# A change to a kernel

A Trainium2 kernel in raw Bass. Each change is traced through the code before it is run; then its result is given, and at the end why.

## The inputs

From the reference program:

~~~python
D_MODEL = 1024
BATCH = 1
SEQ = 256
DEPTH = 1
N_ATTN_HEADS = 8
SUB_HEAD_DIM = 64
V_HEAD_DIM = 2 * SUB_HEAD_DIM
ATTN_WIDTH = N_ATTN_HEADS * V_HEAD_DIM
ROPE_THETA = 10000.0
Q_BLOCK = 128
LAMBDA_BASE = 0.8
LAMBDA_AMP = 0.6
LAMBDA_RATE = 0.3
LRU_WIDTH = 1024
LRU_BLOCKS = 8
LRU_BLOCK_DIM = LRU_WIDTH // LRU_BLOCKS
CONV_WIDTH = 4
CONV_PAD_LEFT = (CONV_WIDTH - 1) // 2
CONV_PAD_RIGHT = CONV_WIDTH - 1 - CONV_PAD_LEFT
LRU_C = 8.0
N_DIRECTIONS = 2
N_GATED_BRANCHES = 2
PROJ_WIDTH = 3 * ATTN_WIDTH + 2 * LRU_WIDTH + N_GATED_BRANCHES * D_MODEL
SPLIT_POINTS = (ATTN_WIDTH, 2 * ATTN_WIDTH, 3 * ATTN_WIDTH,
                3 * ATTN_WIDTH + LRU_WIDTH, 3 * ATTN_WIDTH + 2 * LRU_WIDTH)
N_GROUPS = 4
EXPERTS_PER_GROUP = 4
N_EXPERTS = N_GROUPS * EXPERTS_PER_GROUP
TOP_K_IN_GROUP = 2
EXPERT_HIDDEN = 512
TOKEN_BLOCK = 128
RMS_EPS = 1e-6
DEPTH_2 = 2
HEAD_DIM = 64
N_HEADS = 4
BRANCH_WIDTH = N_HEADS * HEAD_DIM
N_BRANCHES = 4
MLA_Q_RANK = 192
MLA_V_DIM = 64
def setup_inputs(seed=0):
    out = dict(first_inputs(seed))
    for name, value in second_inputs(seed + 1).items():
        if name != "x":
            out[name + "_2"] = value
    return out
def setup_inputs(seed=0):
    import zlib
    import numpy as np
    out = dict(_drawn_inputs(seed))
    spreads = {}
    factors = {'q_norm_gain': 4.316,
     'k_norm_gain': 2.798,
     'lambda_k2': 5.161,
     'lru_ba': 8.0,
     'lru_bi': 5.261,
     'b_group_router': 4.428,
     'b_expert_router': 3.267,
     'mla_q_norm_2': 8.0,
     'mla_kv_norm_2': 8.0,
     'nsa_pos_2': 4.771,
     'nsa_b1_2': 8.0,
     'nsa_b2_2': 8.0,
     'b_merge_2': 8.0}
    for name, (base, spread) in spreads.items():
        noise = np.random.default_rng([zlib.crc32(name.encode()), seed]).standard_normal(out[name].shape)
        drawn = base * np.exp(spread * noise) if base else spread * noise
        out[name] = __import__('jax').numpy.asarray(drawn.astype(out[name].dtype))
    for name, factor in factors.items():
        out[name] = (out[name] * factor).astype(out[name].dtype)
    return out
~~~

## The kernel

This version passes the check below. Parts that the changes do not touch are left out, as marked.

~~~python
import math
from contextlib import ExitStack
import numpy as np
import concourse.bass as bass
from concourse import mybir
P = 128
SEQ = 256
NT = SEQ // P
D = 1024
NC = D // P
PROJ = 7168
HEADS = 8
# ... lines 13 to 32 left out
SLOT = 2048
DENSE, SPARSE, MEDIUM = 3, 12, 4
# ... lines 35 to 60 left out
    def __init__(self, eng, sem, base=0):
        self.eng, self.sem, self.base, self.n = eng, sem, base, 0
    def done(self, instruction):
        instruction.then_inc(self.sem, 1)
        self.n += 1
        return instruction
# ... lines 67 to 69 left out
def two_blocks(nc, w, out, dbg=None):
# ... lines 71 to 73 left out
    with ctx:
        def sb(name, shape, dt=f32):
            return ctx.enter_context(nc.sbuf_tensor(name, shape, dt))
        def sem(name):
            return ctx.enter_context(nc.semaphore(name))
# ... lines 79 to 88 left out
        x_tm = sb("x_tokens", [P, NT, D])
# ... lines 90 to 97 left out
        with ExitStack() as overlay:
# ... lines 99 to 103 left out
            picked = [[over(f"picked_{half}{b}", SLOT)[:, :].rearrange("p (c t) -> p c t", c=NC)
                       for half in ("high", "low")] for b in range(2)]
        with ExitStack() as overlay:
            over("moe_scratch_again", 7 * SLOT, f32)
            pair_rows = over("pair_rows", 2 * SLOT, f32)[:, :].rearrange("p (t z n) -> p t z n", t=NT, z=2)
        pairs = nc.dram_tensor("pairs", (2 * SEQ, D), f32, kind="Internal").ap()
# ... lines 110 to 136 left out
        block_free = [sem(f"block_free{p}") for p in range(2)]
# ... lines 138 to 188 left out
        prep_dve = sem("prepared_dve")
        gates_ready = sem("branch_gates")
        bias_halved = sem("merge_bias_halved")
        l_scores = sem("l_scores")
        l_logs = sem("l_logs")
        l_shift = sem("l_shift")
        l_exp = sem("l_exp")
        l_turned = sem("l_turned")
        l_copied = sem("l_copied")
        l_pv = sem("l_pv")
        l_out = sem("l_out")
        out_ready, stored = sem("out_ready"), sem("stored")
        hid_hi = sem("hidden_high")
        up_rows = sem("first_up_rows")
        hid_rows = sem("first_hidden_rows")
        hid_lo = sem("hidden_low")
        counting = sem("count_constants")
        xn_split = sem("xn_split")
        chosen = sem("experts_chosen")
        counted = sem("places_counted")
        ordered = sem("experts_ordered")
        one_hot = sem("one_hot")
        gathered = sem("gathered")
        picked_hi = sem("picked_high")
        picked_lo = sem("picked_low")
        place_mm = sem("place_products")
        placed = sem("places_ready")
        s_silu = sem("sparse_silu")
        s_hid = sem("sparse_hidden")
        s_turn = sem("sparse_turned")
        s_hi = sem("sparse_hidden_high")
        s_lo = sem("sparse_hidden_low")
        s_out = sem("sparse_out")
# ... lines 222 to 228 stand in the diff
        def matrix(m, order, n_last=512):
            for j in order:
                n = n_last if j == order[-1] else 512
                for h in range(2):
                    tiles.append((k_major(m, 512 * h, 512 * j, n), n))
        T_IN = 0
        w_in = w["w_in"][0]
        matrix(w_in, [6, 7, 8, 9, 0, 1, 2, 3, 4, 5, 10, 11, 12, 13])
        T_LRUO = len(tiles)
        matrix(w["w_lru_o"][0], [0, 1])
        T_ATTNO = len(tiles)
        matrix(w["w_attn_o"][0], [0, 1])
        T_OUT = len(tiles)
        OUT_ORDER = [(0, 0), (1, 0), (0, 1), (1, 1)]
        tiles += [(k_major(w["w_out"][0], 512 * h, 512 * j), 512) for j, h in OUT_ORDER]
        T_MOE = len(tiles)
        tiles += [(None, 512)] * (6 * EXPERTS)
        T_LAYERS = len(tiles)
        COLUMN_BLOCKS = [0, 1, 5, 6, 4, 2, 3]
        for j in COLUMN_BLOCKS:
            tiles += [(None, min(512, PROJ2 - 512 * j))] * 2
        tiles += [(None, 512)] * 28
        def raw_slot(i):
            n = i - SMALL_AT[0]
            return n % (RAW_SLOTS + len(MORE_RAW)) if 0 <= n < T_LAYERS - 4 - SMALL_AT[0] else i % RAW_SLOTS
        def earlier_in_slot(i):
            return [n for n in range(i) if raw_slot(n) == raw_slot(i)]
        def raw_tile(i, n=512):
            at = raw_slot(i)
            return raw[:, at, 0:4 * n] if at < RAW_SLOTS else slot(MORE_RAW[at - RAW_SLOTS])[:, 0:4 * n]
        def raw_landed(eng, i, r=0):
            eng.wait_ge(raw_ready[raw_slot(i)], 16 * (len(earlier_in_slot(i)) + 1) + r * (16 // RAW_SLOTS))
# ... lines 261 to 309 left out
        def low(dve, i, r=0, parts=(0, 1)):
            n = tiles[i][1]
            for part in parts:
                cols = slice(2 * n * part, 2 * n * part + 2 * n)
                dve.wait_ge(hi_ready, split_halves(i, r) + part + 1)
                dve.tensor_tensor(lo_tile(i)[:, half_at(part, n)], raw_tile(i, n)[:, cols],
                                  hi_tile(i)[:, half_at(part, n)].bitcast(f32), ALU.subtract).then_inc(lo_ready, 1)
        def block_read(eng, g):
            eng.wait_ge(block_free[g % 2], g // 2 + 1)
# ... lines 319 to 324 left out
        def norm_act(act, k, t):
            nc.scalar.activation(tm(5)[:, t, :], x_tm[:, t, :], ACT.Square, accum_out=n_ss[:, t:t + 1])\
# ... lines 327 to 334 left out
        def norm_dve(dve, k, t):
            scale_dve(dve, k, t)
            dve.tensor_scalar(xn[:, t, :], x_tm[:, t, :], n_rs[:, t:t + 1], None, ALU.mult).then_inc(src_ready, 1)
# ... lines 338 to 399 left out
        def block_start(pe, g, rb=0):
            if g >= 2:
                pe.wait_ge(block_free[g % 2], g // 2 + rb)
# ... lines 403 to 463 left out
        def rows_out(j, t):
            return bank(2 * j + t), x_tm[:, t, 512 * j:512 * j + 512]
# ... lines 466 to 517 left out
        def free_both(dve, count):
            dve.wait_ge(x_rows, count)
            for p in range(2):
                dve.nop().then_inc(block_free[p], 1)
# ... lines 522 to 620 left out
        def first_act(act):
# ... lines 622 to 634 left out
            def read_block(g):
                act.wait_ge(tile_used, halves_of(2 * g + 2))
                src = pair(g)
                if g < 2:
                    nc.scalar.activation(slot(0)[:, g * 1024:(g + 1) * 1024], src, ACT.Copy)\
                        .then_inc(block_free[g % 2], 1)
                elif g < 4:
                    nc.scalar.activation(slot(1)[:, (g - 2) * 1024:(g - 1) * 1024], src, ACT.Gelu_apprx_tanh)\
                        .then_inc(block_free[g % 2], 1)
                elif g < 10:
# ... lines 645 to 648 left out
                    nc.scalar.activation(dst[:, :, n:n + 512], src.rearrange("p (t n) -> p t n", t=NT), ACT.Copy)\
                        .then_inc(block_free[g % 2], 1)
                else:
# ... lines 652 to 658 left out
                    last.then_inc(block_free[g % 2], 1)
# ... lines 660 to 771 left out
        def first_dve(dve):
# ... lines 773 to 777 left out
            def lows(n):
                for _ in range(n):
                    low(dve, half[0] // 2, parts=(half[0] % 2,))
# ... lines 781 to 1000 left out
        def gate_product(dve, g):
# ... lines 1002 to 1004 left out
            if g < 16:
                block_read(dve, 12 + g % 2)
                dve.scalar_tensor_tensor(m, slot(9)[:, n:n + 1024], 1.0, pair(g), ALU.add, ALU.mult)\
                    .then_inc(block_free[g % 2], 1)
            else:
                t = slot(7)[:, n:n + 1024]
                dve.scalar_tensor_tensor(t, slot(8)[:, n:n + 1024], 1.0, pair(g), ALU.add, ALU.mult)\
                    .then_inc(block_free[g % 2], 1)
                block_read(dve, g)
                dve.tensor_tensor(m, m, t, ALU.add).then_inc(merged_ready, 1)
        M0, B0 = T_MOE, T_MOE // 2
# ... lines 1016 to 1025 left out
            if len(dims) == 1:
                return a
            names = "abcd"[:len(dims)]
            return a.rearrange(f"p ({' '.join(names)}) -> p {' '.join(names)}", **dict(zip(names, dims)))
        g_dif, g_exp = scratch(2, 4), scratch(2, 4)
        e_dif, e_exp = scratch(2), scratch(2)
        w_top = [scratch(2), scratch(2)]
        cs = slot(1)[:, 0:NT * EXPERTS]
        cs_rank = slot(1)[:, 32:32 + NT * EXPERTS].rearrange("p (t r) -> p t r", t=NT)
        place_rank = slot(1)[:, 64:64 + NT * EXPERTS].rearrange("p (t r) -> p t r", t=NT)
        second_rank = slot(1)[:, 96:96 + NT * EXPERTS].rearrange("p (t r) -> p t r", t=NT)
        along, across = slot(1)[:, 128:256], slot(1)[:, 256:257]
        tie_row, row_of = slot(1)[:, 257:273], slot(1)[:, 273:275]
        half_row = slot(1)[:, 275:276]
        silu_n, hid_n, hidT_n = (slot(1)[:, a:a + 256] for a in (512, 768, 1024))
        picked_plain = [fm(7), fm(8)]
        below, ones = mid_hi[:, 6, 0:P], mid_hi[:, 6, P:2 * P]
        sel_r = mid_lo[:, 6, 0:NT * EXPERTS].rearrange("p (t e) -> p t e", t=NT)
        rows_r = mid_lo[:, 6, 32:32 + 2 * NT * EXPERTS].rearrange("p (t r z) -> p t r z", t=NT, z=2)
        one_hots = [m[:, 4:6, :] for m in (mid_hi, mid_lo)]
        y_stage = [tm(11)[:, b, :] for b in range(2)]
        def gate_at(i):
            return M0 + 6 if i == 0 else M0 + 4 + 6 * i if i < MEDIUM else SMALL_AT[i - MEDIUM]
        def up_at(i):
            return gate_at(i) + 2
        def down_at(i):
            if i < MEDIUM:
                return M0 + 14 + 6 * i if i < MEDIUM - 1 else M0 + 30
            j = i - MEDIUM
            return SMALL_AT[j] + 6 - j % 2
        def group_of(i):
            return i // 2 if i < MEDIUM else 2 + (i - MEDIUM) // 4
        def slots_of(i):
# ... lines 1059 to 1071 stand in the diff
            for k in (0, 2):
                half_ready(pe, i, k)
            for s in range(4):
                for k in range(4):
                    for q, (a, b) in enumerate(passes(act_hi, act_lo, i)):
                        last = pe.matmul(pair(g)[:, s * SEQ:(s + 1) * SEQ], b[:, k * 512 + s * P:k * 512 + (s + 1) * P],
                                         a[:, 4 + k, :], start=False, stop=(k == 3 and q == 2), skip_group_check=True)
                if s == 1:
                    last.then_inc(up_rows, 1)
            last.then_inc(tile_used, 2)
        def down_tile(pe, i, g, c0=0, halves=False, k0=0, k1=4):
            if k0 == 0:
                block_start(pe, g)
            for k in range(k0, k1):
                if halves and k % 2 == 0:
                    pe.wait_ge(hid_lo, k // 2 + 1)
                half_ready(pe, i, k)
                for t in range(NT):
                    for q, (a, b) in enumerate(passes(mid_hi, mid_lo, i)):
                        last = pe.matmul(pair(g)[:, t * 512:(t + 1) * 512], a[:, c0 + k, t * P:(t + 1) * P],
                                         b[:, k * 512:(k + 1) * 512], start=(k == 0 and q == 0),
                                         stop=(k == 3 and q == 2))
                half_used(last, k)
        def item_tile(pe, i, out, k0, a_hi, a_lo, cols, first, final):
            for k in range(4):
                half_ready(pe, i, k)
                for q, (a, b) in enumerate(passes(a_hi, a_lo, i)):
                    last = pe.matmul(out, a[:, k0 + k, cols], b[:, k * 512:(k + 1) * 512],
                                     start=(first and k == 0 and q == 0), stop=(final and k == 3 and q == 2))
                half_used(last, k)
        def small_tile(pe, i, out, stationary, first, final):
            raw_landed(pe, i)
            for k in range(4):
# ... lines 1105 to 1142 left out
        def gather_chunk(pe, q, c):
# ... lines 1144 to 1159 left out
            if c == 3:
                for i in members(q):
                    n = slots_of(i).stop - slots_of(i).start
                    for at in range(0, P, n):
                        for t in range(NT):
                            last = pe.matmul(bank(7)[at:at + n, 64 + 2 * i:66 + 2 * i],
                                             one_hots[q % 2][:, t, slots_of(i)].bitcast(f32),
                                             rows_r[:, t, DENSE + i, :].bitcast(f32), start=(t == 0), stop=(t == 1),
# ... lines 1168 to 1226 left out
        def item_down(pe, i):
            pe.wait_ge(s_lo, i + 1)
            for n in range(2):
                if i:
                    pe.wait_ge(s_out, 2 * i - 1 + n)
                else:
                    pe.wait_ge(block_free[1], DB_DOWN[0] // 2 + 1)
                item_tile(pe, down_at(i) + n, bank(2 + n), 0, mid_hi, mid_lo, slice(0, P), True, True)
        def moe_pe(pe):
            def dense_tile(d, part, h, k0=0, k1=4):
                if part == "d":
                    if h == 0 and k0 == 0:
                        pe.wait_ge(hid_lo, d + 2)
                    return down_tile(pe, D_DOWN[d][h], DB_DOWN[d] + h, hidden_at(d), k0=k0, k1=k1)
                if (d, part, h, k0) == (1, "u", 0, 0):
                    pe.wait_ge(s_out, 2 * MEDIUM)
                i, g = (D_GATE[d][h], DB_GATE[d]) if part == "g" else (D_UP[d][h], DB_UP[d])
                feature_tile(pe, i, g, h, act_hi, act_lo, k0=k0, k1=k1)
            for t in range(NT):
                turn_late_pe(pe, 2, xn, t)
            first_routed_tile(pe, M0, B0, 2)
            second_routed_tile(pe, M0 + 1, B0)
            count_places(pe)
            feature_tile(pe, M0 + 2, B0 + 1, 0, act_hi, act_lo)
            up_tile_by_rows(pe, M0 + 3, B0 + 1)
            down_tile(pe, D_DOWN[0][0], DB_DOWN[0], halves=True)
            for c in range(2):
                gather_chunk(pe, 0, c)
            down_tile(pe, D_DOWN[0][1], DB_DOWN[0] + 1)
            for c in range(2, 4):
                gather_chunk(pe, 0, c)
            for i in range(MEDIUM):
# ... lines 1259 to 1262 left out
                if i == 0:
                    pe.wait_ge(block_free[0], DB_DOWN[0] // 2 + 1)
                else:
                    pe.wait_ge(s_silu, i)
                item_tile(pe, gate_at(i), bank(0), 0, *picked[q % 2], cols, True, False)
                if after:
                    gather_chunk(pe, after, 0)
                if i:
                    turn_hidden(pe, i - 1)
                if i % 2 == 0:
                    pe.wait_ge(picked_lo, 4 * q + 4)
                item_tile(pe, gate_at(i) + 1, bank(0), 4, *picked[q % 2], cols, False, True)
                if after:
                    gather_chunk(pe, after, 1)
                if i:
                    pe.wait_ge(s_hid, i)
                item_tile(pe, up_at(i), bank(1), 0, *picked[q % 2], cols, True, False)
                if after:
                    gather_chunk(pe, after, 2)
                item_tile(pe, up_at(i) + 1, bank(1), 4, *picked[q % 2], cols, False, True)
                if after:
                    gather_chunk(pe, after, 3)
                if i:
                    item_down(pe, i - 1)
            pe.wait_ge(s_silu, MEDIUM)
            pe.wait_ge(s_hid, MEDIUM)
            dense_tile(1, "g", 0)
            turn_hidden(pe, MEDIUM - 1)
            dense_tile(1, "g", 1)
            item_down(pe, MEDIUM - 1)
            for i in range(MEDIUM, SPARSE):
                beside, *more = AMID_TILES[i - MEDIUM]
                small_gate_up(pe, i)
                dense_tile(*beside, 0, 2)
                turn_small(pe, i)
                dense_tile(*beside, 2, 4)
                for tile in more:
# ... lines 1300 to 1306 stand in the diff
                    last = token_rows(pe, D_DOWN[DENSE][n], DB_DOWN[DENSE] + n, 0, t, mid_hi, mid_lo, halves=1,
                                      c0=hidden_at(DENSE))
                if t == 0:
                    last.then_inc(out_rows, 1)
        def dense_silu(act, d):
            g = DB_GATE[d]
            act.wait_ge(tile_used, halves_of(D_GATE[d][1] + 1))
            if d == 1:
                act.wait_ge(s_hid, MEDIUM)
            elif d:
                act.wait_ge(hid_lo, d + 1)
            nc.scalar.activation(silu_g, pair(g), ACT.Silu).then_inc(block_free[g % 2], 1)
        def dense_high(act, d):
            g = DB_UP[d]
            act.wait_ge(block_free[g % 2], g // 2 + 1)
            c0 = hidden_at(d)
            nc.scalar.activation(mid_hi[:, c0:c0 + 4, :], hid.rearrange("p (k t) -> p k t", k=4), ACT.Copy)\
                .then_inc(hid_hi, 1)
        def first_hidden_high(act, half):
            if half:
                act.wait_ge(block_free[DB_UP[0] % 2], DB_UP[0] // 2 + 1)
            else:
                act.wait_ge(hid_rows, 1)
            rows = slice(2 * half, 2 * half + 2)
            nc.scalar.activation(mid_hi[:, rows, :], hid.rearrange("p (k t) -> p k t", k=4)[:, rows, :], ACT.Copy)\
                .then_inc(hid_hi, 1)
        def pick_high(act, n):
            q, c = n // 4, n % 4
            to = picked[q][0] if q < 2 else picked_plain[q - 2]
            act.wait_ge(gathered, n + 1)
            for f in range(2):
                last = nc.scalar.activation(to[:, 2 * c + f, :], bank(5 + n % 2)[:, f * SEQ:(f + 1) * SEQ],
                                            ACT.Copy, scale=G2(2 * c + f))
# ... lines 1340 to 1369 left out
        def moe_act(act):
            roots_ready(act)
            for t in range(NT):
                act.wait_ge(x_rows, 1 + t)
                norm_act(act, 1, t)
                if t == 0:
                    high(act, M0)
            high(act, M0 + 1)
# ... lines 1378 to 1380 left out
            high(act, M0 + 2)
            act.wait_ge(src_ready, 6)
            nc.scalar.activation(xn_hi, xn, ACT.Copy).then_inc(xn_split, 1)
            for n in range(6):
# ... lines 1385 to 1387 left out
                high(act, M0 + n + 3)
# ... lines 1389 to 1401 left out
                    pick_high(act, 3)
            for i in range(MEDIUM):
                after = (1, None, 2, 3)[i]
                for n in range(6 if i else 4):
                    high(act, gate_at(i) + n + 3)
                    if after and n < 4:
                        pick_high(act, 4 * after + n)
                    if n == 1 and i:
                        item_high(act, i - 1)
                    if n == 2:
                        item_silu(act, i)
                    if n >= 4:
                        item_out(act, i - 1, n - 4)
            high(act, M0 + 31)
            item_high(act, MEDIUM - 1)
            dense_silu(act, 1)
            for n in range(2):
                item_out(act, MEDIUM - 1, n)
            for i in range(MEDIUM, SPARSE):
                beside, *more = AMID_TILES[i - MEDIUM]
                high(act, DENSE_AT[beside])
                small_silu(act, i)
                for tile in more:
                    high(act, DENSE_AT[tile])
                if i == SPARSE - 1:
                    high(act, M0 + 92)
                small_turned(act, i)
                for d, part, h in (beside, *more):
                    if (part, h) == ("g", 1):
                        dense_silu(act, d)
                    if (part, h) == ("u", 1):
                        dense_high(act, d)
# ... lines 1434 to 1440 stand in the diff
            dve.wait_ge(block_free[g_gate % 2], g_gate // 2 + 1)
            if d == 1:
                dve.wait_ge(s_turn, MEDIUM)
            dve.tensor_tensor(hid, pair(g), silu_g, ALU.mult).then_inc(block_free[g % 2], 1)
            dve.wait_ge(hid_hi, d + 2)
            c0 = hidden_at(d)
            dve.tensor_tensor(mid_lo[:, c0:c0 + 4, :], hid.rearrange("p (k t) -> p k t", k=4),
                              mid_hi[:, c0:c0 + 4, :].bitcast(f32), ALU.subtract).then_inc(hid_lo, 1)
        def first_hidden(dve, half):
            g, cols = DB_UP[0], slice(512 * half, 512 * half + 512)
            if half:
                dve.wait_ge(tile_used, halves_of(D_UP[0][1] + 1))
            else:
                dve.wait_ge(up_rows, 1)
                dve.wait_ge(block_free[DB_GATE[0] % 2], DB_GATE[0] // 2 + 1)
            dve.tensor_tensor(hid[:, cols], pair(g)[:, cols], silu_g[:, cols], ALU.mult)\
                .then_inc(*((block_free[g % 2], 1) if half else (hid_rows, 1)))
        def first_hidden_low(dve, half):
            dve.wait_ge(hid_hi, half + 1)
            rows = slice(2 * half, 2 * half + 2)
            dve.tensor_tensor(mid_lo[:, rows, :], hid.rearrange("p (k t) -> p k t", k=4)[:, rows, :],
                              mid_hi[:, rows, :].bitcast(f32), ALU.subtract).then_inc(hid_lo, 1)
        def dense_add(dve, d, n, before):
            g = DB_DOWN[d] + n
            dve.wait_ge(tile_used, halves_of(D_DOWN[d][n] + 1))
            dve.wait_ge(block_free[before % 2], before // 2 + 1)
            for t in range(NT):
                xs = x_tm[:, t, 512 * n:512 * n + 512]
                c = cs[:, t * EXPERTS:t * EXPERTS + 1] if d == 0 else cs_rank[:, t, d - 1:d]
                last = dve.scalar_tensor_tensor(xs, pair(g)[:, t * 512:(t + 1) * 512], c, xs, ALU.mult, ALU.add)
            last.then_inc(block_free[g % 2], 1)
        def first_match(dve, own, values, best, out4):
# ... lines 1473 to 1521 left out
        def weigh(dve, own, g_one, one1, one2):
# ... lines 1523 to 1527 left out
            w1, w2 = w_top
# ... lines 1529 to 1544 left out
        def order_experts(dve, own):
            E = EXPERTS
# ... lines 1547 to 1549 left out
            wide = scratch(2, E, E)
# ... lines 1551 to 1569 left out
            return place, is_rank, wide
        def by_rank(dve, own, is_rank, wide, out, values):
            E = EXPERTS
            own.done(dve.tensor_tensor(wide, is_rank.unsqueeze(1).broadcast_to([P, NT, E, E]),
                                       values.unsqueeze(2).broadcast_to([P, NT, E, E]), ALU.mult))
            own.wait()
            own.done(dve.tensor_reduce(out, wide, AX.X, ALU.add))
            own.wait()
        def pair_rows_of(dve, own, is_rank, wide, second):
            by_rank(dve, own, is_rank, wide, second_rank, second.rearrange("p t g e -> p t (g e)"))
# ... lines 1580 to 1582 left out
        def pick_tokens(dve, q):
            if q >= 2:
                dve.wait_ge(place_mm, q - 1)
            for t in range(NT):
                for i in members(q):
                    cols = slots_of(i)
                    last = dve.tensor_scalar(one_hots[q % 2][:, t, cols], along[:, 0:cols.stop - cols.start],
                                             place_rank[:, t, DENSE + i:DENSE + i + 1], None, ALU.is_equal)
# ... lines 1591 to 1593 left out
            dve.wait_ge(picked_hi, n + 1)
            for f in range(2):
                k = 2 * c + f
                last = dve.scalar_tensor_tensor(picked[q % 2][1][:, k, :], bank(5 + n % 2)[:, f * SEQ:(f + 1) * SEQ],
                                                G2(k), picked[q % 2][0][:, k, :].bitcast(f32), ALU.mult, ALU.subtract)
            last.then_inc(picked_lo, 1)
        def pair_places(dve, own, q):
            these = members(q)
            k = len(these)
            sums, at = scratch(2 * k), scratch(k)
            dve.wait_ge(place_mm, q + 1)
            own.done(dve.tensor_copy(sums, bank(7)[:, 64 + 2 * these[0]:64 + 2 * these[0] + 2 * k]))
            own.wait()
            two = sums.rearrange("p (j z) -> p j z", z=2)
            own.done(dve.scalar_tensor_tensor(at, two[:, :, 1], -4.0 * SEQ, two[:, :, 0], ALU.mult, ALU.add))
            own.wait()
            to = place_i[:, these[0]:these[0] + k]
            if q < 2:
                dve.tensor_scalar(to, at, 4.0 * SEQ, None, ALU.add).then_inc(placed, 1)
            else:
                dve.tensor_scalar(to, at, 2.0, half_row, ALU.mult, ALU.add).then_inc(placed, 1)
        def small_hidden(dve, i):
            dve.wait_ge(tile_used, halves_of(up_at(i) + 2))
            dve.wait_ge(s_silu, i + 1)
            dve.wait_ge(s_turn, i)
            dve.tensor_tensor(hid_n, SMALL_UP, silu_n, ALU.mult).then_inc(s_hid, 1)
        def item_hidden(dve, i):
            dve.wait_ge(tile_used, halves_of(up_at(i) + 2))
            dve.wait_ge(s_silu, i + 1)
            if i:
                dve.wait_ge(s_turn, i)
            dve.tensor_tensor(hid_s, bank(1), silu_s, ALU.mult).then_inc(s_hid, 1)
        def item_low(dve, i):
# ... lines 1627 to 1638 stand in the diff
            low(dve, M0 + 1)
            dve.wait_ge(router_split, 1)
            dve.tensor_tensor(router_w[:, :, 1, :], prm("router_w").rearrange("p (k n) -> p k n", k=NC),
                              router_w[:, :, 0, :].bitcast(f32), ALU.subtract).then_inc(router_split, 1)
            turn_dve(dve, 2, act_hi, act_lo, G2)
            dve.wait_ge(counting, 2)
            own.done(dve.tensor_scalar(below, along, across, None, ALU.is_lt))
            own.done(dve.tensor_scalar(ones, along, 0.0, None, ALU.is_ge))
            own.done(dve.tensor_scalar(half_row, across, 63.5, 8.0 * SEQ, ALU.is_gt, ALU.add))
            low(dve, M0 + 2)
            dve.wait_ge(xn_split, 1)
            dve.tensor_tensor(xn_lo, xn, xn_hi.bitcast(f32), ALU.subtract).then_inc(xn_split, 1)
            at = [M0 + 3]
            def between(n):
                for _ in range(n):
                    low(dve, at[0])
                    at[0] += 1
            between(1)
            g_one, one1, one2, second = choose(dve, own)
            place, is_rank, wide = order_experts(dve, own)
            between(1)
            by_rank(dve, own, is_rank, wide, place_rank, place)
            between(1)
            assert at[0] == M0 + 6, at
            first_hidden(dve, 0)
            pick_tokens(dve, 0)
            first_hidden_low(dve, 0)
            first_hidden(dve, 1)
            first_hidden_low(dve, 1)
            pair_rows_of(dve, own, is_rank, wide, second)
            low(dve, M0 + 6)
            weigh(dve, own, g_one, one1, one2)
            pick_tokens(dve, 1)
            by_rank(dve, own, is_rank, wide, cs_rank, cs.rearrange("p (t e) -> p t e", t=NT))
            low(dve, M0 + 7)
            pick_low(dve, 0)
            pick_low(dve, 1)
            dense_add(dve, 0, 0, B0 - 2)
            low(dve, M0 + 8)
            pick_low(dve, 2)
            pick_low(dve, 3)
            dense_add(dve, 0, 1, B0 - 1)
            pair_places(dve, own, 0)
            for i in range(MEDIUM):
                after = (1, None, 2, 3)[i]
                for n in range(6 if i else 4):
                    low(dve, gate_at(i) + n + 3)
                    if after and n < 4:
                        if after < 2:
                            pick_low(dve, 4 * after + n)
                    if n == 1 and i:
                        item_low(dve, i - 1)
                    if n == 2 and i in (1, 2):
                        pick_tokens(dve, i + 1)
                    if n == 3:
                        item_hidden(dve, i)
                        if after:
                            pair_places(dve, own, after)
            low(dve, M0 + 31)
            item_low(dve, MEDIUM - 1)
            for i in range(MEDIUM, SPARSE):
                beside, *more = AMID_TILES[i - MEDIUM]
                low(dve, DENSE_AT[beside])
                small_hidden(dve, i)
                for tile in more:
                    low(dve, DENSE_AT[tile])
                if i == SPARSE - 1:
                    low(dve, M0 + 92)
                for d, part, h in (beside, *more):
                    if (part, h) == ("u", 1):
# ... lines 1709 to 1721 stand in the diff
                    dve.wait_ge(out_rows, 2)
                for n in range(2):
                    o, xs = rows_out(n, t)
                    last = dve.scalar_tensor_tensor(xs, o, cs_rank[:, t, DENSE - 1:DENSE], xs, ALU.mult, ALU.add)
                last.then_inc(x_rows, 1)
                if t == 0:
                    norm_dve(dve, 2, 0)
                    low(dve, TB)
            free_both(dve, 4)
        def expert_source(m, e, k0, c0):
            return m[bass.ds(e, 1)][:, k0:k0 + 512, c0:c0 + 512].rearrange("o (k p) n -> p (o k) n", p=P)
        def moe_sp(sp):
            wg, wu, wd = (w[n][0] for n in ("w_expert_gate", "w_expert_up", "w_expert_down"))
            def gate_up(m, at, e):
                for h in range(2):
                    load_tile(sp, at + h, 0, (expert_source(m, e, 512 * h, 0), 512))
            def down(at, e):
                for h in range(2):
                    load_tile(sp, at + h, 0, (expert_source(wd, e, 0, 512 * h), 512))
            def dense_load(tile, e):
                d, part, h = tile
                source = expert_source(wd, e, 0, 512 * h) if part == "d" else \
                    expert_source(wg if part == "g" else wu, e, 512 * h, 0)
                load_tile(sp, DENSE_AT[tile], 0, (source, 512))
            gate_up(wg, D_GATE[0][0], 0)
            gate_up(wu, D_UP[0][0], 0)
            down(D_DOWN[0][0], 0)
            sp.wait_ge(ordered, 1)
            def expert(r):
                return sp.value_load(order_i[0:1, r:r + 1], min_val=0, max_val=EXPERTS - 1)
            before = None
            for i in range(MEDIUM):
                e = expert(DENSE + i)
                gate_up(wg, gate_at(i), e)
                gate_up(wu, up_at(i), e)
# ... lines 1757 to 1765 stand in the diff
                gate_up(wg, gate_at(i), e)
# ... lines 1767 to 1778 stand in the diff
            for n in range(4):
                pool.dma_start(pairs[n * P:(n + 1) * P, :], slot(6)[:, 0:1024]).then_inc(zeroed, 16)
        def moe_pool(pool):
            pool.wait_ge(merged_ready, 2)
            pool.iota(along, [[1, P]], base=0, channel_multiplier=0, allow_small_or_imprecise_dtypes=True)
            pool.iota(across, [[0, 1]], base=0, channel_multiplier=1, allow_small_or_imprecise_dtypes=True)
            pool.iota(row_of, [[2 * P, NT]], base=0, channel_multiplier=2, allow_small_or_imprecise_dtypes=True)
            pool.iota(tie_row, [[-1, EXPERTS]], base=EXPERTS - 1, channel_multiplier=0,
                      allow_small_or_imprecise_dtypes=True).then_inc(counting, 1)
            pool.wait_ge(counting, 1)
            pool.memset(tie_row[:, 0:1], -2.0 * EXPERTS * SEQ).then_inc(counting, 1)
            pool.wait_ge(zeroed, 64)
            for i in range(SPARSE):
                pool.wait_ge(s_out, 2 * i + 2)
                pool.wait_ge(placed, group_of(i) + 1)
                if i < MEDIUM:
                    to, rows, n = pairs[:, :], y_stage[i % 2], 2 * SEQ
                else:
                    to, rows, n = pairs[:, :].rearrange("r (h n) -> (r h) n", h=2), y_stage[i % 2][:, 0:512], 4 * SEQ
                pool.indirect_dma_start(to, bass.IndirectOffsetOnAxis(ap=place_i[:, i:i + 1], axis=0), rows, None,
# ... lines 1799 to 1805 stand in the diff
        GATES_FIRST = W_CMP - W_GATE
        B_GATE, B_BRANCH, B_LOUT = 8, 16, 24
        TB, BB = T_LAYERS, T_MOE // 2 + 16
        def gate_tile(n):
            return W_GATE + n if n < GATES_FIRST else W_CMP + 2 + n - GATES_FIRST
        def branch_tile(half, br):
            return W_BRANCH + 2 * half + br // 2
        KINDS = ["A", "D", "B", "cmp", "slc", "win"]
        GROUPS_L = [(kind, t) for kind in KINDS for t in range(NT)]
        NG = len(GROUPS_L)
        PREPARED = [t == 0 and kind not in ("slc", "win") for kind, t in GROUPS_L]
        ROUNDS = [t + 1 if kind != "cmp" else 1 for kind, t in GROUPS_L]
        FIRST_ROUND = [sum(ROUNDS[:g]) for g in range(NG + 1)]
        NR = FIRST_ROUND[NG]
        G = [gate_tile(n) for n in range(16)]
        AHEAD = [[(5, 0, 4)], [(6, 2, 4)], [(13, 0, 4)], [(G[0], 2, 4)], [(G[5], 0, 4)], [(G[6], 2, 4)],
                 [(G[10], 0, 3)], [(G[11], 0, 2)], [(G[12], 0, 2)], [(G[13], 0, 2)], [(G[14], 0, 2)], [(G[15], 0, 2)]]
        BETWEEN = [[(6, 0, 2)], [(7, 0, 2), (7, 2, 4)], [(G[0], 0, 2)], [(G[1], 0, 2), (G[1], 2, 4)],
                   [(G[6], 0, 2)], [(G[7], 0, 2), (G[7], 2, 4)], [(G[10], 3, 4)], [(G[11], 2, 4)],
                   [(G[12], 2, 4)], [(G[13], 2, 3), (G[13], 3, 4)], [(G[14], 2, 4)], [(G[15], 2, 3), (G[15], 3, 4)]]
        D_SCORES = 7
        proj = arena[:, 0:NT * PROJ2].rearrange("p (t n) -> p t n", t=NT)
        kTs = arena[:, 7168:8192].rearrange("p (h t) -> p h t", h=4)
        gates = slot(4, 4)
        y_tm = tm(8)
        mask_at = 9 * SLOT
        mask_all = arena[:, mask_at:mask_at + 5 * 512]
        mask = {m: arena[:, mask_at + 512 * n:mask_at + 512 * n + 512].rearrange("p (t k) -> p t k", t=NT)
                for n, m in enumerate(MASKS)}
        pTs = arena[:, mask_at + 2560:mask_at + 3072]
        qTs = arena[:, mask_at + 3072:mask_at + 4096].rearrange("p (h t) -> p h t", h=4)
        uq = slot(7)[:, 0:768].rearrange("p (k n) -> p k n", k=2)
        ukv = slot(7)[:, 768:1280]
# ... lines 1839 to 1867 left out
        def layer_pe(pe, l):
# ... lines 1869 to 1876 left out
            def evicted(g):
                pe.wait_ge(block_free[(BB + g) % 2], (BB + g) // 2 + 1 + rb)
# ... lines 1879 to 2048 left out
        def layer_act(act, l):
# ... lines 2050 to 2054 left out
            def evict(g):
# ... lines 2056 to 2059 left out
                nc.scalar.activation(proj[:, :, 512 * j:512 * j + n], src, ACT.Copy)\
                    .then_inc(block_free[(BB + g) % 2], 1)
            def evicted(g):
                act.wait_ge(block_free[(BB + g) % 2], (BB + g) // 2 + 1 + rb)
# ... lines 2064 to 2066 left out
            def feed_gate(n):
                feed(gate_tile(n))
                if n % 2:
# ... lines 2070 to 2075 left out
                    last.then_inc(block_free[g % 2], 1)
# ... lines 2077 to 2259 left out
        def layer_dve(dve, l):
# ... lines 2261 to 2263 left out
            def feed(n, parts=(0, 1)):
                low(dve, TB + n + 2, r, parts)
            turn_rows_dve(dve, k, act_hi, act_lo, NGAIN, 0)
            low(dve, TB + 1, r)
# ... lines 2268 to 2363 left out
            def arguments(g, kind, t):
# ... lines 2365 to 2370 left out
                if kind == "D":
# ... lines 2372 to 2382 left out
                    if t:
                        dve.nop().then_inc(block_free[(BB + D_SCORES) % 2], 1)
# ... lines 2385 to 2510 left out
            for half in range(2):
                g = BB + B_BRANCH - 2 + half
                dve.wait_ge(block_free[g % 2], g // 2 + 1 + rb)
# ... lines 2514 to 2518 left out
            def add_parts(half):
                g = BB + B_BRANCH + 4 * half + 3
                m = merged_part(half, 0)
                dve.wait_ge(block_free[g % 2], g // 2 + 1 + rb)
# ... lines 2523 to 2526 left out
            for half in range(2):
                for br in range(4):
# ... lines 2529 to 2531 left out
                    dve.scalar_tensor_tensor(merged_part(half, br), gate, 1.0, pair(g), ALU.add, ALU.mult)\
                        .then_inc(block_free[g % 2], 1)
# ... lines 2534 to 2546 left out
            if l + 1 < LAYERS:
                norm_dve(dve, l + 3, 0)
                low(dve, TB, r + L_TILES)
# ... lines 2550 to 2561 left out
        def layer_pool(pool, l):
            rb = l * (L_BLOCKS // 2)
            for half in range(2):
                for br in (1, 2):
                    g = BB + B_BRANCH + 4 * half + br
                    pool.wait_ge(block_free[g % 2], g // 2 + 1 + rb)
# ... lines 2568 to 2601 left out
        def last_dve(dve, t):
            dve.wait_ge(gain_in, 16)
            scale_dve(dve, LAYERS + 2, t)
            dve.scalar_tensor_tensor(xn[:, t, :], x_tm[:, t, :], n_rs[:, t:t + 1], gain_row, ALU.mult, ALU.mult)\
# ... lines 2606 to 2612 left out
        def _(sp):
            for t in range(NT):
                sp.dma_start(x_tm[:, t, :], w["x"][0][t * P:(t + 1) * P, :]).then_inc(x_in[t], 16)
# ... lines 2616 to 2622 left out
        def _(pool):
# ... lines 2624 to 2629 left out
            for l in range(LAYERS):
                for g in (BB - 2, BB - 1):
                    pool.wait_ge(block_free[g % 2], g // 2 + 1 + l * (L_BLOCKS // 2))
# ... lines 2633 to 2637 left out
                if l + 1 < LAYERS:
                    for g in (BB + B_BRANCH - 2, BB + B_BRANCH - 1):
                        pool.wait_ge(block_free[g % 2], g // 2 + 1 + l * (L_BLOCKS // 2))
# ... lines 2641 to 2751 left out
~~~

## The check

Each version is built for the chip and then run in the instruction-level simulator with its race detector on. The run must end, and the outputs must be finite and agree with the reference within bounds. A version can fail by a data race, a semaphore race, a deadlock, NaN or inf, wrong values, a read of memory that it has not written, or a refusal by the build. The simulator fills memory that was never written with NaN and refuses most reads of bytes that still belong to an earlier tile. The race detector takes semaphore waits and drains, with what follows from them, as order. Queue order serves between TensorE's matmuls and transposes, except in the row-tile case below; on another engine it does not order a compute instruction's write after an earlier compute instruction's read, whatever the distance. It also counts as data races, when nothing orders them, two engines on one PSUM bank and 32-partition quadrant, reads included; two matmuls from different row tiles of one tiling mode into one bank and quadrant; and two Pool instructions in which different Q7 cores both read or both write the same 16 partitions, the cores being counted from each operand's start partition. A wait on an engine's compute instruction covers its earlier compute instructions. Most reads of SBUF or PSUM bytes last written under another tensor's name are refused, padding included.

## Change 1, to the kernel above

~~~diff
--- before.py
+++ after.py
@@ -222,7 +222,7 @@
         scattered = [sem(f"scattered{b}") for b in range(2)]
         pairs_clear = sem("pairs_clear")
         zeroed = sem("pairs_zeroed")
-        rows_in = sem("pair_rows_in")
+        rows_in = [sem(f"pair_rows_in{t}") for t in range(NT)]
         tiles, blocks = [], []
         def k_major(m, k0, c0, n=512):
             return m[k0:k0 + 512, c0:c0 + n].rearrange("(k p) n -> p k n", p=P)
@@ -1059,13 +1059,15 @@
             return slice(i % 2 * P, i % 2 * P + P) if i < MEDIUM else slice(i % 4 * 64, i % 4 * 64 + 64)
         def members(q):
             return range(2 * q, 2 * q + 2) if q < 2 else range(4 * q - 4, 4 * q)
-        DENSE_TILES = [(d, part, h) for d in range(1, DENSE + 1) for part in "gud" for h in range(2)]
+        DENSE_TILES = [(d, part, h) for d, part in ((1, "g"), (1, "u"), (1, "d"), (2, "g"), (2, "u"), (3, "g"), (3, "u"),
+                                                    (2, "d"), (3, "d")) for h in range(2)]
         DENSE_AT = dict(zip(DENSE_TILES, [M0 + 28, M0 + 29, *AMID, *range(M0 + 92, M0 + 96)]))
         AMID_TILES = [[DENSE_TILES[2 + AMID.index(n)] for n in range(a + 4, a + 6 - j % 2)] for j, a in enumerate(SMALL_AT)]
         D_GATE, D_UP, D_DOWN = ([[M0 + 2 * z, M0 + 2 * z + 1]] + [[DENSE_AT[d, part, h] for h in range(2)]
                                                                   for d in range(1, DENSE + 1)]
                                 for z, part in enumerate("gud"))
-        DB_GATE, DB_UP, DB_DOWN = ([B0 + 4 * d + z for d in range(DENSE + 1)] for z in range(3))
+        DB_GATE, DB_UP = [B0, B0 + 4, B0 + 8, B0 + 10], [B0 + 1, B0 + 5, B0 + 9, B0 + 11]
+        DB_DOWN = [B0 + 2, B0 + 6, B0 + 12, B0 + 14]
         def hidden_at(d):
             return 4 if d == DENSE else 0
         def up_tile_by_rows(pe, i, g):
@@ -1300,7 +1302,7 @@
                     dense_tile(*tile)
                 small_down(pe, i)
             for h in range(2):
-                dense_tile(DENSE, "u", h)
+                dense_tile(DENSE - 1, "d", h)
             pe.wait_ge(hid_lo, DENSE + 2)
             for t in range(NT):
                 for n in range(2):
@@ -1434,7 +1436,6 @@
                 small_out(act, i)
             for n in range(93, 96):
                 high(act, M0 + n)
-            dense_high(act, DENSE)
         def dense_hidden(dve, d):
             g, g_gate = DB_UP[d], DB_GATE[d]
             dve.wait_ge(tile_used, halves_of(D_UP[d][1] + 1))
@@ -1627,12 +1628,11 @@
             dve.wait_ge(s_hi, i + 1)
             dve.tensor_tensor(mid_lo[:, 0:4, 0:P], bank(4).rearrange("p (k t) -> p k t", k=4),
                               mid_hi[:, 0:4, 0:P].bitcast(f32), ALU.subtract).then_inc(s_lo, 1)
-        def add_pairs(dve, own):
-            dve.wait_ge(rows_in, 16)
+        def add_pairs(dve, own, t):
+            dve.wait_ge(rows_in[t], 16)
             for z in range(2):
-                for t in range(NT):
-                    own.done(dve.scalar_tensor_tensor(x_tm[:, t, :], pair_rows[:, t, z, :], w_top[z][:, t:t + 1],
-                                                      x_tm[:, t, :], ALU.mult, ALU.add))
+                own.done(dve.scalar_tensor_tensor(x_tm[:, t, :], pair_rows[:, t, z, :], w_top[z][:, t:t + 1],
+                                                  x_tm[:, t, :], ALU.mult, ALU.add))
                 own.wait()
         def moe_dve(dve, own):
             norm_dve(dve, 1, 1)
@@ -1709,13 +1709,14 @@
                         dense_hidden(dve, d)
                     if part == "d":
                         dense_add(dve, d, h, DB_DOWN[d] if h else DB_DOWN[d - 1] + 1)
-            for n in range(93, 96):
-                low(dve, M0 + n)
-            dense_hidden(dve, DENSE)
-            dve.wait_ge(block_free[(DB_DOWN[DENSE - 1] + 1) % 2], (DB_DOWN[DENSE - 1] + 1) // 2 + 1)
-            add_pairs(dve, own)
+            low(dve, M0 + 93)
+            low(dve, M0 + 94)
+            for h in range(2):
+                dense_add(dve, 2, h, DB_DOWN[2] if h else DB_DOWN[1] + 1)
+            low(dve, M0 + 95)
             dve.wait_ge(block_free[(DB_DOWN[DENSE - 1] + 1) % 2], (DB_DOWN[DENSE - 1] + 1) // 2 + 1)
             for t in range(NT):
+                add_pairs(dve, own, t)
                 if t:
                     dve.wait_ge(tile_used, halves_of(D_DOWN[DENSE][1] + 1))
                 else:
@@ -1757,9 +1758,9 @@
                 if i:
                     down(down_at(i - 1), before)
                 before = e
-            wide = expert(0)
+            wides = {1: expert(0)}
             for h in range(2):
-                dense_load((1, "g", h), wide)
+                dense_load((1, "g", h), wides[1])
             down(down_at(MEDIUM - 1), before)
             for i in range(MEDIUM, SPARSE):
                 e = expert(DENSE + i)
@@ -1767,12 +1768,13 @@
                 gate_up(wu, up_at(i), e)
                 for tile in AMID_TILES[i - MEDIUM]:
                     if tile[1:] == ("g", 0):
-                        wide = expert(tile[0] - 1)
-                    dense_load(tile, wide)
+                        wides[tile[0]] = expert(tile[0] - 1)
+                    dense_load(tile, wides[tile[0]])
                 down(down_at(i), e)
-            for part in "ud":
+            for d in (2, 3):
+                e = expert(d - 1)
                 for h in range(2):
-                    dense_load((DENSE, part, h), wide)
+                    dense_load((d, "d", h), e)
         def clear_pairs(pool):
             pool.memset(slot(6)[:, 0:1024], 0.0).then_inc(pairs_clear, 1)
             pool.wait_ge(pairs_clear, 1)
@@ -1799,7 +1801,9 @@
                                         bounds_check=n - 1, oob_is_err=False).then_inc(scattered[i % 2], 16)
             for b in range(2):
                 pool.wait_ge(scattered[b], 16 * (SPARSE // 2))
-            pool.dma_start(pair_rows, pairs[:, :].rearrange("(t p z) n -> p t z n", p=P, z=2)).then_inc(rows_in, 16)
+            for t in range(NT):
+                pool.dma_start(pair_rows[:, t, :, :], pairs[t * SEQ:(t + 1) * SEQ, :].rearrange("(p z) n -> p z n", z=2))\
+                    .then_inc(rows_in[t], 16)
         L_TILES, L_BLOCKS = 40, 26
         W_GATE, W_CMP, W_BRANCH, W_OUT = 14, 23, 32, 36
         EARLY_A = 4
~~~

### Trace

1. Hunks in order.
   - `rows_in` becomes two semaphores.
   - `DENSE_TILES` moves (3,g) and (3,u) before (2,d). `DB_GATE`, `DB_UP` and `DB_DOWN` become explicit lists.
   - The PE tail runs `dense_tile(2, "d", h)` instead of (3,u).
   - The ACT tail loses `dense_high(act, DENSE)`.
   - `add_pairs` takes `t`.
   - The DVE tail becomes low 93, low 94, two `dense_add(2, h)`, low 95, then `add_pairs` inside the row loop.
   - SP keeps `wides` per expert and reloads experts 1 and 2 for the tail.
   - Pool splits the `pair_rows` load in two.

2. Tile table. There are 18 names, against 2 + 12 + 4 indices. The names at M0+28 and M0+29 are (1,g). AMID holds 1u, 1d, 2g, 2u, 3g, 3u, and M0+92..95 hold 2d0, 2d1, 3d0, 3d1. `AMID_TILES` by j:
   - j=0 [1u0,1u1], j=1 [1d0], j=2 [1d1,2g0], j=3 [2g1]
   - j=4 [2u0,2u1], j=5 [3g0], j=6 [3g1,3u0], j=7 [3u1]

   Everything through j=4 is as before. PE consumes 92 and 93 through `dense_tile(DENSE - 1, "d", h)`, then 94 and 95 through `token_rows`, so `tile_used` still climbs in index order.

3. Block numbers. T_MOE is 28+4+4+4 = 40, so B0 = 20, which is even. Gates take offsets 0, 4, 8, 10; ups 1, 5, 9, 11; downs 2, 3, 6, 7, 12, 13, 14, 15. Each of 0..15 appears once, gates are even and ups odd. BB = B0+16 still fits.

4. Do the `block_free` counts stay serial? Even parity: 28 is freed by `dense_silu(2)` at j=3, 30 by `dense_silu(3)` at j=6, 32 by `dense_add(2,0)`, and 34 by `free_both`. Odd parity: 29 is freed by `dense_hidden(2)` at j=4, 31 by `dense_hidden(3)` at j=7, 33 by `dense_add(2,1)`, and 35 by `free_both`. The rule `pe.wait_ge(block_free[g % 2], g // 2 + rb)` makes block 30 wait for 15, the release of 28. Block 32 waits for 16 (30 freed) and 33 waits for 16 on odd (31 freed). Each increment depends on the preceding one of its parity, so no count can be met by the wrong one.

5. Is `silu_g` overwritten early? `dense_silu(3)` waits `hid_lo, d + 1` = 4. `hid_lo` is 2 after d=0, 3 after d=1 and 4 after `dense_hidden(2)`. That closes the DVE read of `silu_g`. `hid` is rewritten by `dense_hidden(3)`, whose wait on block 30 comes from the ACT that waited for `hid_lo` 4. This covers the DVE's own earlier read of `hid`. The ACT read is covered by `hid_hi` 4.

6. Two hidden buffers are now live together. `hidden_at(2)` is rows 0..3 and `hidden_at(3)` is rows 4..7, so they are disjoint. Rows 4..6 also hold `one_hots`, `below`, `ones`, `sel_r` and `rows_r`. Does a gather still read them at j=7? The gathers of groups 1, 2 and 3 run inside the `range(MEDIUM)` loop, with after = 1, 2, 3, and `members(3)` is 8..11, so the last group ends there. `dense_hidden(3)` waits for `tile_used` of a later PE tile, and `dense_high(3)` waits for the DVE's release of block 31. Both follow those PE reads. The small items' buffers `silu_n`, `hid_n` and `hidT_n` lie in slot(1).

7. Trip i=11 by hand.
   - ACT issues high(3u1), silu, high(M0+92), turned, then `dense_high(3)`.
   - DVE issues low(3u1), small hidden, low(M0+92), then `dense_hidden(3)`.
   - PE runs gate/up, 3u1 halves, turn, 3u1 rest, then small down.

   DVE waits for 3u1 used, which needs nothing behind `dense_high`. ACT waits for block 31 from DVE, and DVE then waits for `hid_hi` 5 from ACT. There is no cycle. The removed tail `dense_high(act, DENSE)` is replaced by the loop's `(part, h) == ("u", 1)` branch, which now sees d=3, so it still runs once. The same holds for `dense_hidden`.

8. PE tail. 2d0 waits for `hid_lo` 4 and even block_free 16; 2d1 needs odd 16, high 93 and low 93. DVE issued low 93 and low 94 before its first `dense_add`, so it does not starve PE. `dense_add(2,0)` waits for tile 92, and `dense_add(2,1)` for tile 93. Tile 95 needs low 95, which follows `dense_add(2,1)`; that needs only tile 93. No loop forms.

9. Does 3d overwrite banks that `dense_add(2, h)` still reads? Formerly `hid_lo` 5 alone implied both pairs were free. Now blocks 34 and 35 must wait for 32 and 33. The call passes `DB_DOWN[DENSE] + n, 0, t`, with the g that `block_start(pe, g, rb)` takes, but the body of `token_rows` is left out. The arguments agree with such a wait; the line itself is not shown.

10. DVE accumulation into `x_tm`. `dense_add(2,0)` waits with before = B0+7, the release by `dense_add(1,1)`, which covers (1,0). h=1 waits for B0+12. The tail then waits for B0+13 before `add_pairs`. Each z step ends in `own.wait()`, so z=1 reads the landed z=0, and the final rows follow another `own.wait()`. `own` still gains four.

11. Pair load. `pairs[t * SEQ:(t + 1) * SEQ]` with "(p z) n" gives row 256t+2p+z, equal to the old "(t p z)". The destination `pair_rows[:, t, :, :]` is [128,2,1024], partitions in dim 0. Both DMAs follow the scatter waits, and each has its own semaphore at 16, so partial increments cannot mix.

12. `x_rows` 3 now comes before `add_pairs(1)`. Can a consumer overwrite `pair_rows[:,1]` or `w_top`? On `x_rows` 3, `norm_act(act, 2, 0)` writes `tm(5)[:, 0, :]`. Pool's layer prologue waits for blocks BB-2 and BB-1, released by `free_both(dve, 4)` after both rows, so it is closed. `pair_rows` starts 7 slots into its overlay. The places of that overlay and of `scratch`, which holds `w_top`, are left out. The new early access includes `tm(5)`, `n_ss` and `xn`, plus the tile TB split, whose buffers were already cycling.

13. SP. `wides[1]` exists before j=0. `wides[2]` is loaded at j=2 and used through j=4; `wides[3]` is loaded at j=5 and used through j=7. The tail loads expert(1) for 2d and expert(2) for 3d in tile order 92..95. DVE weights use `cs_rank[:, t, d - 1:d]`, column 1 for d=2, and `DENSE - 1` for d=3. These agree.

14. Weighing. Ordering, counts, weights and addresses agree wherever lines are printed. The riskiest new access is 3d's matmul into the banks that `dense_add(2, h)` reads; `block_start`'s `block_free[g % 2], g // 2 + rb`, fed by the printed g, should close it. Next is `norm_act(2, 0)` ahead of `add_pairs(1)`. Forecast: the version passes, with a data race as the remaining possibility.

Verdict before the run: it passes the check (chance of passing: 80 in 100).

### Result

The version passed the check.

## Why change 1 passed

A near version failed with a semaphore race:

~~~text
SemaphoreRace: DVE (I-9913) waits for semaphore $208 pair_rows_in >= 16, which can be met by Pool (I-910) (incremented it to 16) and also by Pool (I-911) (incremented it to 32): on hardware the wait may pass after either.
~~~

From that version to this one:

~~~diff
--- before.py
+++ after.py
@@ -223,5 +223,5 @@
         pairs_clear = sem("pairs_clear")
         zeroed = sem("pairs_zeroed")
-        rows_in = sem("pair_rows_in")
+        rows_in = [sem(f"pair_rows_in{t}") for t in range(NT)]
         tiles, blocks = [], []
         def k_major(m, k0, c0, n=512):
@@ -1630,5 +1630,5 @@
                               mid_hi[:, 0:4, 0:P].bitcast(f32), ALU.subtract).then_inc(s_lo, 1)
         def add_pairs(dve, own, t):
-            dve.wait_ge(rows_in, 16 * t + 16)
+            dve.wait_ge(rows_in[t], 16)
             for z in range(2):
                 own.done(dve.scalar_tensor_tensor(x_tm[:, t, :], pair_rows[:, t, z, :], w_top[z][:, t:t + 1],
@@ -1804,5 +1804,5 @@
             for t in range(NT):
                 pool.dma_start(pair_rows[:, t, :, :], pairs[t * SEQ:(t + 1) * SEQ, :].rearrange("(p z) n -> p z n", z=2))\
-                    .then_inc(rows_in, 16)
+                    .then_inc(rows_in[t], 16)
         L_TILES, L_BLOCKS = 40, 26
         W_GATE, W_CMP, W_BRANCH, W_OUT = 14, 23, 32, 36
~~~

The change splits the load of `pair_rows` into two DMAs, so that `add_pairs` for t=0 can start before the rows of t=1 arrive. It could most easily have broken there. Pool issues both DMAs with no wait between them, and each adds 16 on completion. The line that keeps it right is `.then_inc(rows_in[t], 16)`, paired with `dve.wait_ge(rows_in[t], 16)`: each semaphore has one incrementer and one target.

The near version had one `rows_in` and waited for `16 * t + 16`. Its message says that the wait for 16 "can be met by Pool (I-910)" and "also by Pool (I-911)". That is t=0's wait, which t=1's DMA could satisfy. The message states the rule. The DMA page of the Trainium skill gives the ground: completion is not FIFO, and two DMAs in flight should not share a semaphore, since early engine completions of one can fill the other's count. On a chip, t=0 could therefore read rows not yet landed (not run). The original kernel had a single DMA and a single wait for 16, so nothing could mix.

The reordered blocks also hold where printed: 28, 30, 32, 34 and 29, 31, 33, 35 are freed in turn.

The trace in hindsight. Step 11 decided it: each load has "its own semaphore at 16, so partial increments cannot mix", the very line that separates the near version. Step 14 ranked the 3d banks as riskier. Recounted: B0 = 20, BB = 36, twelve AMID tiles, `hid_lo` reaching 5, four `own` increments, row 256t+2p+z. Step 9 rested on the left-out body of `token_rows`. Step 12 rested on left-out overlay places and guessed that TB's buffers were "already cycling". Step 8 left the reuse of split-tile slots to unprinted lines. The pass settles these doubts for the simulator's check only.

To carry over. When one DMA is split into several in flight, so that a consumer can start on the first part, check that each part has its own completion semaphore; a shared one with rising targets does not say which part has landed.
